# A change to a kernel

A Trainium2 kernel in raw Bass. Each change is traced through the code before it is run; then its result is given, and at the end why.

## The inputs

From the reference program:

~~~python
D_MODEL = 1024
BATCH = 1
SEQ = 256
DEPTH = 2
DEC_BATCH = 8
DEC_SEQ = 4
PAST_LEN = 2048
PAGE_SIZE = 128
N_A_LAYERS = DEPTH // 2
N_B_LAYERS = DEPTH - N_A_LAYERS
N_DENSE = (DEPTH + 1) // 2
N_MOE = DEPTH // 2
CONV_WIDTH = 31
N_HEADS = 16
HEAD_DIM = 64
N_KV_HEADS = 4
GROUP = N_HEADS // N_KV_HEADS
BLOCK = 64
TOP_N = 16
WINDOW = 512
CMP_HIDDEN = 2 * HEAD_DIM
FORCE_SCORE = 1e4
Q_BLOCK = 32
N_BUCKETS = 32
MAX_EXACT = N_BUCKETS // 2
MAX_DISTANCE = 128
D_FF = 2816
N_EXPERTS = 8
TOP_K_EXPERTS = 2
D_FF_EXPERT = 2816
KV_SLOTS = 6
PAGED_SLOTS = 4
EPS = 1e-6
NEG = -1e30
TINY = 1e-30
kernel_name = "yoco_conformer_conv_nsa_decoder_step"
~~~

The reference program's inputs, by name, type and shape:

~~~text
x_prompt: float32 [1, 256, 1024]
x_sample: float32 [8, 4, 1024]
cache_kv: float32 [160, 128, 4, 4, 64]
state_win_kv: float32 [8, 512, 2, 4, 64]
state_conv: float32 [1, 8, 30, 1024]
page_table: int32 [8, 16]
norm_mix: float32 [2, 1024]
norm_ffn: float32 [2, 1024]
norm_kv: float32 [1024]
norm_final: float32 [1024]
conv_w_pw1: float32 [1, 1024, 2048]
conv_b_pw1: float32 [1, 2048]
conv_w_dw: float32 [1, 31, 1024]
conv_b_dw: float32 [1, 1024]
conv_ln_g: float32 [1, 1024]
conv_ln_b: float32 [1, 1024]
conv_w_pw2: float32 [1, 1024, 1024]
conv_b_pw2: float32 [1, 1024]
w_kv: float32 [1024, 1536]
cmp_pos: float32 [2, 64, 64]
cmp_w1: float32 [2, 4096, 128]
cmp_w2: float32 [2, 128, 64]
nsa_w_in: float32 [1, 1024, 1072]
nsa_w_out: float32 [1, 1024, 1024]
rel_bias: float32 [32, 16]
ffn_w_gate: float32 [1, 1024, 2816]
ffn_w_up: float32 [1, 1024, 2816]
ffn_w_down: float32 [1, 2816, 1024]
moe_w_router: float32 [1, 1024, 8]
moe_w_gate: float32 [1, 8, 1024, 2816]
moe_w_up: float32 [1, 8, 1024, 2816]
moe_w_down: float32 [1, 8, 2816, 1024]
~~~

## The kernel

This version passes the check below. Parts that the changes do not touch are left out, as marked.

~~~python
import math
from contextlib import ExitStack
import numpy as np
import concourse.bass as bass
from concourse import mybir
F32 = mybir.dt.float32
I32 = mybir.dt.int32
ALU = mybir.AluOpType
ACT = mybir.ActivationFunctionType
AXX = mybir.AxisListType.X
P = 128
D = 1024
KD = D // P
TP, NB, TS = 256, 8, 4
TSN = NB * TS
T = TP + TSN
TILES = [(0, 128), (128, 128), (256, 32)]
PAST, PAGE, NPG, NPHYS = 2048, 128, 16, 160
CW = 31
NH, HD, NKV, G = 16, 64, 4, 4
KVC = NKV * HD
BLOCK, TOPN, WIN = 64, 16, 512
NBLK = PAST // BLOCK
NSB = NBLK + 1
NFREE = NBLK - 2
NBK = 32
DFF, FC = 2816, 22
NE = 8
GC = 3 * NH
EPS, NEG, TINY, FORCE = 1e-6, -1e30, 1e-30, 1e4
PAIRS = NB // 2
RING = 5
SLOT = 2048
MRING = 11
# ... lines 35 to 40 left out
TOE = 2 * P + P - 1
# ... lines 42 to 102 left out
def build(nc, a, out):
    ctx = ExitStack()
    with ctx:
        sem_names = {}
        def sem(name):
            if name not in sem_names:
                sem_names[name] = ctx.enter_context(nc.semaphore(name))
            return sem_names[name]
        base0 = ctx.enter_context(nc.sbuf_tensor("arena", [P, ARENA // 4], F32))
        cursor = [0]
        def view(off, *shape, parts=P):
# ... lines 114 to 119 left out
            kw = {names[i]: shape[i] for i in range(len(shape))}
            return v.rearrange(f"p ({' '.join(names)}) -> p {' '.join(names)}", **kw)
        def take(*shape, parts=P):
            off = cursor[0]
            cursor[0] += int(np.prod(shape))
            return view(off, *shape, parts=parts)
        ring = take(RING, SLOT)
        hT = take(KD, T)
        XNT = cursor[0]
        xnT = take(KD, T)
        OT = xnT
        vec = take(96 + 248)
        ident = take(P)
        ones = take(P)
        eps = take(1)
        rstd = take(T)
        KV0 = cursor[0]
        kv = take(3, 6 * KVC)
        QT0 = cursor[0]
        QT = take(KD, T)
        kcT = take(2, NB, NBLK)
        vc = take(NB, KVC, parts=NBLK)
        kcTp = take(2, 2, 4)
        SMALL0 = cursor[0]
        small = take(64)
        gsc = take(4)
        pagesI = base0[0:1, cursor[0]:cursor[0] + P].bitcast(I32)
        cursor[0] += P
        KT = take(2, 2, T)
        pbias = take(2)
        R1 = cursor[0]
        def phase():
            cursor[0] = R1
        kvflat = kv.rearrange("p a b -> p (a b)")
        NFP, NFS = KD * (CW - 1 + TP), KD * NB * (CW - 1 + TS)
        fullP = kvflat[:, 0:NFP].rearrange("p (c t) -> p c t", c=KD)
        fullS = kvflat[:, NFP:NFP + NFS].rearrange("p (c b t) -> p c b t", c=KD, b=NB)
# ... lines 157 to 162 stand in the diff
        w2d = take(2, HD)
        hid = take(2, P)
        chd = take(2, P)
        pz = take(2, P)
        tprod = take(KD, TSN)
        pageA = take(2, NPG, KVC)
        top_cmp = cursor[0]
        pageB = ring[:, 0:4, :].rearrange("p (s u) (n x) -> p s (u n) x", s=2, n=8)
        pw2w = pageA.rearrange("p s n x -> p (s n x)").rearrange("p (j k n) -> p j k n", j=4, k=KD)
        phase()
        w1 = take(2, 32, P)
        cursor[0] = R1 + HD * P
        xnat = take(3, D)
        scn = take(2, D, parts=120)
        vrow = take(3, P)
        assert cursor[0] <= R1 + 2 * HD * P
# ... lines 179 to 182 left out
        convo = take(3, D)
        Hf = take(FC, T)
        tail = Hf.rearrange("p a b -> p (a b)")[:, 4 * T:4 * T + KD * 240].rearrange("p (a b) -> p a b", a=KD)
# ... lines 186 to 189 left out
        ohs = take(WIN + TSN + NBLK)
        RB = take(P)
        rel4 = take(NH)
        lastb = take(1)
        ownt = take(4)
        maskn = take(PAIRS, TSN)
        maskw = take(4)
        rowh = take(NH)
        rowhalf = take(2)
        samekv = take(P)
        earlier = take(NFREE, NFREE)
        edge = take(NFREE)
        b31 = take(1)
# ... lines 203 to 205 left out
        maskc = take(2, 4)
        biasc = take(2, 4, NH)
        wr = take(KD, NE)
        before = take(P)
        flip = take(P)
        earl8 = take(64)
        erow = take(NE)
        ranked = take(3, NE - 1)
# ... lines 214 to 216 left out
        ohtoe = take(TOE, parts=NBK + 1)
        rel33 = take(NH, parts=NBK + 1)
        ohcp = take(8, P, parts=NBK)
        wgate = take(KD, GC)
        toe = take(TOE, parts=NH)
        rowt = take(PAIRS, P, parts=TSN)
# ... lines 223 to 333 left out
        ps = ctx.enter_context(nc.psum_tensor("ps", [P, 8, 512], F32))
# ... lines 335 to 337 left out
        MIX0, MIX1, FFN0, FFN1, KVN, FIN, BPW1, BDW, LNG, LNB, BPW2 = 0, 8, 16, 24, 32, 40, 48, 64, 72, 80, 88
# ... lines 339 to 341 left out
        def cols(w, c0, slot, n=256):
# ... lines 343 to 382 left out
        START = dict(pw1=0, ffn=8, down=30, kv=41, win=47, wout=51)
        assert START["wout"] + 4 == NPRE
        slot_used = sem("slot_used")
        BIAS_ROWS, QUERY_ROWS, FOLDS, BIASES, QUERIES, BLOCK_VALUES = range(1, 7)
# ... lines 387 to 415 left out
        def cmp_page(eng, name, dst, n, pg):
            src = a["cache_kv"][bass.ds(pg, 1), :, 0:2].rearrange("g l s k d -> (g l) s (k d)")
            eng.dma_start(dst[:, :, n, :], src).then_inc(sem(name), 16)
# ... lines 419 to 424 left out
        def kv_unit(eng, page, pr, u):
# ... lines 426 to 429 left out
            if pr == 0:
                eng.wait_ge(sem("projected"), BLOCK_KEYS)
# ... lines 432 to 439 left out
            if kt < 4:
                for n, pg in enumerate(pages):
                    row = base0[:, k0 + n * KVC:k0 + (n + 1) * KVC]
                    dst = bass.AP(tensor=row.tensor, offset=row.offset, ap=[list(row.ap[0]), [v0 - k0, 2], [1, KVC]])
                    src = a["cache_kv"][bass.ds(pg, 1), :, 2:4].rearrange("g l s k d -> (g l) s (k d)")
                    eng.dma_start(dst, src).then_inc(sem(key_sem(pr, u)), 16)
            else:
                w = a["state_win_kv"][2 * pr + b2].rearrange("(n l) s k d -> l n s (k d)", l=P)
                eng.dma_start(view(k0, 4, KVC), w[:, :, 0, :]).then_inc(sem(key_sem(pr, u)), 16)
                eng.dma_start(view(v0, 4, KVC), w[:, :, 1, :]).then_inc(sem(key_sem(pr, u)), 16)
        def vector_rows(eng, rows):
            for src, r0, j in rows:
                eng.dma_start(vrow[r0:r0 + src.shape[0], j, :], src).then_inc(sem("in_vec"), 16)
# ... lines 453 to 461 left out
        def _(sp):
            def weights(g0, g1):
                for g in range(g0, g1):
                    if g >= RING:
                        sp.wait_ge(slot_used, g - RING + 1)
                    s = g % RING
                    for dst, src in plan[g](ring[:, s, :]):
                        sp.dma_start(dst, src).then_inc(full[s], 16)
# ... lines 470 to 489 left out
            sp.wait_ge(slot_used, 8)
# ... lines 491 to 498 left out
            sp.wait_ge(sem("cmp_used"), NB - 1)
# ... lines 500 to 502 left out
            sp.wait_ge(sem("cmp_used"), NB)
# ... lines 504 to 515 left out
            def expert_slot(e, turn, k):
                slot = mslots[k % MRING]
                if k < 22:
# ... lines 519 to 521 left out
                    dst = slot.rearrange("p (k n) -> p k n", k=kn)
                else:
                    r0 = (k - 22) * 2 * P
                    src = a["moe_w_down"][0][e, r0:r0 + 2 * P, :].rearrange("e (k p) n -> p (e k) n", p=P)
                    dst = slot.rearrange("p (k n) -> p k n", k=2)
                sp.dma_start(dst, src).then_inc(mfull[k % MRING][0], 16)
            def expert_slots(e, turn, k0=0):
                for k in range(k0, 33):
                    last = k - MRING
                    if last < 0:
                        sp.wait_ge(slot_used, turn * 11 + (M0 + k - 10))
# ... lines 533 to 539 left out
            for k in range(MRING):
                if k < RING:
                    sp.wait_ge(slot_used, M0 + k - RING + 1)
# ... lines 543 to 553 left out
            for t, (t0, n) in enumerate(TILES):
                sp.wait_ge(sem("y_ready"), t + 1)
                dst = out["y_prompt"][0, t0:t0 + n] if t < 2 else out["y_sample"].rearrange("b t d -> (b t) d")
                sp.dma_start(dst, hN[0:n, t, :]).then_inc(sem("y_stored"), 16)
            sp.wait_ge(sem("y_stored"), 48)
        @block.gpsimd
        def _(gp):
# ... lines 561 to 564 left out
            gp.wait_ge(slot_used, START["pw1"] + 2)
# ... lines 566 to 582 left out
            gp.wait_ge(sem("cmp_used"), NB)
            nc.gpsimd.tensor_copy(tail.rearrange("p c (b r) -> p c b r", b=NB), fullS[:, :, :, TS:])\
              .then_inc(sem("tail_ready"), 1)
            gp.wait_ge(sem("convout_ready"), 3)
# ... lines 587 to 602 left out
            gp.dma_start(gam, bass.AP(tensor=gain.tensor, offset=gain.offset, ap=[[0, P], [1, D]])).then_inc(sem("gam_in"), 16)
# ... lines 604 to 618 left out
        def _(act):
            sc = nc.scalar
            link = Link(act, "act_chain")
            act.dma_start(ident, a["ident"]).then_inc(sem("in_ident"), 16)
            vector_rows(act, vectors_in)
            def norm(n, bank=0):
                act.wait_ge(sem("norm_sum"), n + 1)
                sc.activation(rstd, ps[:, bank, 0:T], ACT.Sqrt, scale=1.0 / D, bias=eps).then_inc(sem("norm_root"), 1)
            for c in range(KD):
                act.wait_ge(sem("x_ev"), c + 1)
                sc.activation(acc[:, c, :], hT[:, c, :], ACT.Square).then_inc(sem("norm_sq"), 1)
# ... lines 630 to 635 left out
            def weight_shared(kvi):
                act.wait_ge(sem(f"w1_in{kvi}"), 8 * 16)
                for r in range(2):
                    own, other = slice(64 * r, 64 * r + 64), slice(64 - 64 * r, 128 - 64 * r)
                    sc.activation(w1d[own, kvi, 32:HD], w1d[other, kvi, 0:32], ACT.Copy).then_inc(sem("w1_shared"), 1)
            for u in range(4):
                act.wait_ge(sem("pw1_scaled"), 2 * u + 1)
# ... lines 643 to 645 left out
                ins.then_inc(sem("gate_act"), 1)
# ... lines 647 to 653 left out
            def hidden_out(b):
                act.wait_ge(sem("cmp_used"), b + 1)
                bk = 2 * (b % 2)
                sc.activation(hid, ps[:, bk:bk + 2, 0:P], ACT.Copy).then_inc(sem("hid_ev"), 1)
            def hidden_act(b):
                act.wait_ge(sem("cmp_tr"), b + 1)
                h = ps[:, 4, 0:2 * P].rearrange("p (r s n k) -> p s k n r", r=2, s=2, k=NKV)
                for kvi in range(2):
                    ins = sc.activation(chd[:, kvi, :].rearrange("p (k n r) -> p k n r", k=NKV, r=2), h[:, kvi], ACT.Silu,
                                        bias=pbias[:, kvi:kvi + 1])
                ins.then_inc(sem("ch_ready"), 1)
            def blocks_out(b):
                act.wait_ge(sem("co_mm"), b + 1)
                sc.activation(kcT[:, :, b, :], ps[:, 5, 0:2 * NBLK].rearrange("p (a b) -> p a b", a=2), ACT.Copy)
                sc.activation(vc[:, b, :], ps[0:NBLK, 5, 256:256 + KVC], ACT.Copy).then_inc(sem("co_ev"), 1)
# ... lines 669 to 671 left out
            for j in range(4):
                q = slice(32 * j, 32 * j + 1)
                ins = sc.activation(pz[q], ps[q, 6:8, 0:P], ACT.Copy)
            ins.then_inc(sem("pz_ready"), 1)
            act.wait_ge(sem("pb_mm"), 1)
            sc.activation(pbias, ps[:, 5, 254:256], ACT.Copy).then_inc(sem("pb_ready"), 1)
            act.wait_ge(sem("pb_ready"), 1)
            hidden_act(0)
            blocks_out(0)
            for b in range(1, NB - 1):
                hidden_out(b)
                if b == NB - 2:
                    act.wait_ge(sem("ln_sum"), 1)
                    sc.activation(rstd, ps[:, 6, 0:T], ACT.Copy, scale=1.0 / D).then_inc(sem("ln_mean"), 1)
                hidden_act(b)
                blocks_out(b)
            act.wait_ge(sem("ln_sum"), 2)
            act.wait_ge(sem("ln_centred"), 2)
            sc.activation(rstd, ps[:, 7, 0:T], ACT.Sqrt, scale=1.0 / D, bias=eps).then_inc(sem("ln_root"), 1)
            for c in range(KD):
                if c % (KD // 2) == 0:
                    act.wait_ge(sem("ln_hat"), 1 + c // (KD // 2))
                sc.activation(xnT[:, c, :], acc[:, c, :], ACT.Silu, scale=vec[:, LNG + c:LNG + c + 1],
                              bias=vec[:, LNB + c:LNB + c + 1]).then_inc(sem("swish_ready"), 1)
            hidden_out(NB - 1)
            for kvi in range(2):
                act.dma_start(w1[:, kvi], a["cmp_w1"][kvi].rearrange("(l s d) h -> (l s) d h", s=2, d=32))\
# ... lines 699 to 740 stand in the diff
            act.dma_start(toe_dram, toe).then_inc(sem("toe_out"), 16)
            act.wait_ge(sem("toe_out"), 16)
# ... lines 743 to 756 stand in the diff
                              kv[:, t, 0:4 * KVC]).then_inc(sem("kvp_stored"), 16)
                act.dma_start(out["win_prompt"][0, t * P:(t + 1) * P].rearrange("t s k d -> t (s k d)"),
                              kv[:, t, 4 * KVC:]).then_inc(sem("stored_a"), 16)
            act.dma_start(out["kv_sample"].rearrange("b t s k d -> (b t) (s k d)"), kv[0:TSN, 2, 0:4 * KVC])\
               .then_inc(sem("stored_a"), 16)
            act.dma_start(out["win_sample"][:, WIN - TS:].rearrange("b t s k d -> b t (s k d)"),
                          kv[0:TSN, 2, 4 * KVC:]).then_inc(sem("stored_a"), 16)
            for s in range(2):
                act.wait_ge(sem("projected"), KEYS + s)
                sc.activation(KT[:, s], ps[:, 4 + 2 * s:6 + 2 * s, 0:T], ACT.Copy).then_inc(sem("kt_ev"), 1)
            act.wait_ge(sem("kvp_stored"), 32)
            for n in range(4):
                for s in range(2):
                    srcp = out["kv_prompt"][0][n * BLOCK:(n + 1) * BLOCK, s].rearrange("l k d -> l (k d)")
                    act.dma_start(cpbuf[:, s, n, :], shifted(srcp)).then_inc(sem("cp_in"), 16)
            for j in range(4):
                act.wait_ge(slot_used, START["win"] + j + 1)
                bk = 2 * (j % 4)
                sc.activation(QT[:, 2 * j:2 * j + 2, :], ps[:, bk:bk + 2, 0:T], ACT.Copy, scale=HD ** -0.5)\
                  .then_inc(sem("q_ev"), 1)
            act.wait_ge(sem("projected"), GATES)
            sc.activation(gateP[:, 0:2, :], ps[:, 0:2, 0:GC], ACT.Sigmoid)
            sc.activation(gateP[0:TSN, 2, :], ps[0:TSN, 2, 0:GC], ACT.Sigmoid).then_inc(sem("gate_ready"), 1)
            def keys_out():
                for q in range(2):
                    s = slice(64 * q, 64 * q + 64)
                    ins = sc.activation(kcTp[s, :, q, :], ps[s, 4, 0:8].rearrange("p (a b) -> p a b", a=2), ACT.Copy)
                return ins
            act.wait_ge(sem("kct_zero"), 1)
            sc.activation(small[:, 6:7], ident[:, 0:1], ACT.Silu)
            act.wait_ge(sem("projected"), BLOCK_PARTS)
            sc.activation(part, ps[:, 0, 0:P], ACT.Copy).then_inc(sem("pch_ready"), 1)
            act.wait_ge(sem("projected"), BLOCK_HIDDEN)
            sc.activation(chid, ps[:, 1, 0:16], ACT.Silu, bias=pbias[:, 0:1])
            sc.activation(chidV, ps[:, 1, 16:32].rearrange("p (k n) -> p k n", k=NKV).unsqueeze(2).to_broadcast([P, NKV, NH, 4]),
                          ACT.Silu, bias=pbias[:, 1:2]).then_inc(sem("pch_ready"), 1)
            act.wait_ge(sem("projected"), BLOCK_KEYS)
# ... lines 794 to 803 left out
            def pa_turned(i):
                w, nk = i % 2, P * (i % 2 + 1)
                act.wait_ge(sem("pa_tr"), i + 2)
                sc.activation(PTp[:, w].rearrange("p (q i) c -> p q (i c)", q=2)[:, :, 0:2 * nk],
                              ps[:, 4:6, 0:2 * nk], ACT.Copy).then_inc(sem("pa_pt"), 1)
# ... lines 809 to 815 left out
            sc.activation(PTc, ps[0:64, 6, 0:2 * P].rearrange("p (a b) -> p a b", a=2), ACT.Copy).then_inc(sem("pa_pt"), 1)
# ... lines 817 to 827 left out
            for pr in range(PAIRS):
# ... lines 829 to 839 left out
                for c in range(5):
# ... lines 841 to 843 left out
                    dst = PTa[:, 4 * c:4 * c + 4, :] if c < 4 else PTb
# ... lines 845 to 865 left out
            def rows_in(n):
                act.wait_ge(sem("xt_mm"), n)
                sc.activation(XeT, ps[:, 0:2, :].rearrange("p a (b c) -> p (a b) c", c=P), ACT.Copy).then_inc(sem("xe_ev"), 1)
# ... lines 869 to 875 left out
            def experts(turn):
                for u in range(11):
# ... lines 878 to 880 left out
                    sc.activation(ee[:, u % 2], ps[:, 2 + u % 2, 0:2 * P], ACT.Silu).then_inc(sem("gu_exp"), 1)
                rows_in(turn + 2)
                next_rows(turn + 2)
                act.wait_ge(slot_used, turn * 11 + (M0 + 11))
                act.wait_ge(sem("y_put"), y_before(turn))
                sc.activation(Ye, ps[:, 4:6, :].rearrange("p a b -> p (a b)"), ACT.Copy).then_inc(sem("y_ev"), 1)
# ... lines 887 to 889 left out
            def fewer(n, turn, ng):
                def columns_in(u):
                    c0, cn = hcol(ng, u), hrow(ng, u) // 2
                    act.wait_ge(sem("ht_mm"), n * 11 + (u + 1))
                    sc.activation(HT[:, c0:c0 + cn], ps[:, 7, 64:64 + cn], ACT.Copy).then_inc(sem("ht_ev"), 1)
# ... lines 895 to 904 left out
                act.wait_ge(slot_used, turn * 11 + (M0 + 11))
                act.wait_ge(sem("y_put"), y_before(turn))
                y = Ye[:, 0:ng * 256].rearrange("p (g c) -> p g c", g=ng)
                sc.activation(y, ps[:, 4:4 + ng, 0:256], ACT.Copy).then_inc(sem("y_ev"), 1)
# ... lines 909 to 938 left out
        def _(dve):
# ... lines 940 to 950 left out
            for c in range(KD):
                dve.wait_ge(sem("x_mm"), c + 1)
                v.tensor_copy(hT[:, c, :], ps[:, 1 + c % 4, 0:T]).then_inc(sem("x_ev"), 1)
                v.tensor_scalar(xnT[:, c, :], ps[:, 1 + c % 4, 0:T], vec[:, MIX0 + c:MIX0 + c + 1], None, ALU.mult)\
                 .then_inc(sem("norm_out"), 1)
            def norm_tail(n):
                dve.wait_ge(sem("norm_root"), n + 1)
                link(v.reciprocal(rstd, rstd))
                for c in range(KD):
                    col = NORM[n] + c
                    v.scalar_tensor_tensor(out=xnT[:, c, :], in0=hT[:, c, :], scalar=vec[:, col:col + 1],
                                           in1=rstd, op0=ALU.mult, op1=ALU.mult).then_inc(sem("norm_out"), 1)
            def norm(n, sq):
                for c in (slice(0, KD // 2), slice(KD // 2, KD)):
                    v.tensor_tensor(sq[:, c, :], hT[:, c, :], hT[:, c, :], ALU.mult).then_inc(sem("norm_sq"), 1)
                norm_tail(n)
            dve.wait_ge(sem("norm_root"), 1)
            link(v.reciprocal(rstd, rstd))
            value = acc[:, KD - 2:, :]
            pair = rstd.unsqueeze(1).to_broadcast([P, 2, T])
            def glu(u):
                bk = 4 * (u % 2)
                e = e0[:, u % 2]
                dve.wait_ge(slot_used, START["pw1"] + 2 * u + 2)
                v.tensor_tensor(e, ps[:, bk + 2:bk + 4, 0:T], pair, ALU.mult).then_inc(sem("pw1_scaled"), 1)
                v.tensor_tensor(value, ps[:, bk:bk + 2, 0:T], pair, ALU.mult).then_inc(sem("pw1_scaled"), 1)
                dve.wait_ge(sem("pw1_scaled"), 2 * u + 2)
                dve.wait_ge(sem("gate_act"), u + 1)
# ... lines 979 to 988 left out
            def taps(u, w0, w1_):
                dve.wait_ge(sem("pw1_ev"), u + 1)
                for w in range(w0, w1_):
                    for c in (2 * u, 2 * u + 1):
                        o, f = acc[:, c, 0:TP], fullP[:, c, w:w + TP]
                        tap = vec[:, TAP + 8 * w + c:TAP + 8 * w + c + 1]
                        if w == 0:
                            ins = v.tensor_scalar(o, f, tap, vec[:, BDW + c:BDW + c + 1], ALU.mult, ALU.add)
# ... lines 997 to 1012 left out
            v.memset(small[:, 1:2], 0.0).then_inc(sem("conv_done"), 1)
            dve.wait_ge(sem("tail_acc"), CW + 1)
            dve.wait_ge(sem("ln_mean"), 1)
            halves = (slice(0, KD // 2), slice(KD // 2, KD))
            every = rstd.unsqueeze(1).to_broadcast([P, KD // 2, T])
            for c in halves:
                link(v.tensor_tensor(acc[:, c, :], acc[:, c, :], every, ALU.subtract))
                v.tensor_tensor(sqc[:, c, :], acc[:, c, :], acc[:, c, :], ALU.mult).then_inc(sem("ln_centred"), 1)
            dve.wait_ge(sem("ln_root"), 1)
            link(v.reciprocal(rstd, rstd))
            for c in halves:
                v.tensor_tensor(acc[:, c, :], acc[:, c, :], every, ALU.mult).then_inc(sem("ln_hat"), 1)
            for j in range(4):
                dve.wait_ge(sem("pw2_mm"), j + 1)
                for c in range(2):
                    cc = 2 * j + c
                    ins = v.scalar_tensor_tensor(out=hT[:, cc, :], in0=ps[:, 2 * j + c, 0:T],
# ... lines 1030 to 1050 stand in the diff
                                             in1=rstd, op0=ALU.mult, op1=ALU.mult)
            ins.then_inc(sem("prepared"), 1)
            for kvi in range(2):
                c0 = 80 * kvi
                first, second = (ident[:, c:c + 16].rearrange("p (b k) -> p k b", k=NKV) for c in (c0, c0 + 32))
# ... lines 1056 to 1065 stand in the diff
            dve.wait_ge(sem("q_ev"), 4)
            qv = QT[:, :, TP:T].rearrange("p (a g) (b t) -> p a g b t", a=2, b=NB)
            for q in range(2):
                for pr in range(2):
                    s = slice(64 * q, 64 * q + 64)
                    for b in range(2):
                        v.tensor_copy(Qbd[s, 4 * b:4 * b + 4, pr, q],
                                      qv[s, pr, :, 4 * b:4 * b + 4].rearrange("p g b t -> p b g t"))
            for pr in range(PAIRS):
                dve.wait_ge(sem("projected"), GATE_ROWS)
                tmp = small[:, 16:64].rearrange("p (h b) -> p h b", h=NH)
                link(v.tensor_tensor(tmp, ps[:, 6, pr * GC:(pr + 1) * GC].rearrange("p (h b) -> p h b", h=NH),
                                     rowh.unsqueeze(2).to_broadcast([P, NH, 3]), ALU.mult))
                link(v.tensor_reduce(gateS[:, pr, :], tmp.rearrange("p h b -> p b h"), AXX, ALU.add))
            v.memset(small[:, 0:1], 0.0).then_inc(sem("prepared"), 1)
            dve.wait_ge(sem("projected"), BLOCK_KEYS)
            link(v.tensor_reduce(ofhead, ident[0:64, 0:64].rearrange("p (h n) -> p h n", n=4), AXX, ALU.add))
# ... lines 1083 to 1087 left out
            ins.then_inc(sem("prepared"), 1)
            def blocks_in():
                dve.wait_ge(sem("pa_qk"), 1)
                link(v.tensor_tensor(Pc, ps[:, 6, 0:P].rearrange("p (t h n) -> p t h n", t=2, n=4),
                                     biasc.rearrange("p t n h -> p t h n"), ALU.add))
                link(v.tensor_reduce(mc, Pc, AXX, ALU.max))
                v.tensor_tensor(Pc, Pc, mc.unsqueeze(3).to_broadcast([P, 2, NH, 4]), ALU.subtract)                 .then_inc(sem("pa_max"), 1)
            def blocks_out():
                dve.wait_ge(sem("pa_exp"), 1)
                link(v.tensor_tensor(Pc, Pc, maskc.unsqueeze(2).to_broadcast([P, 2, NH, 4]), ALU.mult))
                link(v.tensor_reduce(cs, Pc, AXX, ALU.add))
                link(v.tensor_scalar(cs, cs, TINY, None, ALU.max))
                link(v.reciprocal(cs, cs))
                link(v.tensor_tensor(cs, cs, gateP[:, 0:2, :].rearrange("p t (h n) -> p t h n", n=3)[:, :, :, 0], ALU.mult))
                v.tensor_tensor(Pc, Pc, cs.unsqueeze(3).to_broadcast([P, 2, NH, 4]), ALU.mult).then_inc(sem("pa_p"), 1)
# ... lines 1103 to 1134 left out
            v.memset(small[:, 5:6], 0.0).then_inc(sem("prompt_done"), 1)
# ... lines 1136 to 1160 left out
            for pr in range(PAIRS):
# ... lines 1162 to 1173 left out
                v.tensor_tensor(Sx[:, NS:NS + 4], Sx[:, NS:NS + 4], maskw, ALU.add).then_inc(sem("s_ev"), 1)
# ... lines 1175 to 1205 left out
                for q in range(2):
                    s = slice(64 * q, 64 * q + 64)
                    for a2 in range(2):
                        dst = OT[s, 4 * a2:4 * a2 + 4, pr * 8 + TP:pr * 8 + TP + 8].rearrange("p g (b t) -> p g b t", b=2)
                        ins = v.tensor_copy(dst, ov[s, a2, q])
                ins.then_inc(sem("ot_ev"), 1)
            for j in range(4):
                dve.wait_ge(slot_used, START["wout"] + j + 1)
# ... lines 1214 to 1287 left out
            def experts(e, turn):
                for u in range(11):
# ... lines 1290 to 1292 left out
                    if u == 0:
                        dve.wait_ge(slot_used, turn * 11 + M0)
# ... lines 1295 to 1333 left out
        def _(pe):
            mm, tr = nc.tensor.matmul, nc.tensor.transpose
# ... lines 1336 to 1339 left out
            tr(ps[:, 7, 256:380], vrow[0:124, 2, :], ident[0:124, 0:124]).then_inc(sem("vec_mm"), 1)
            pe.wait_ge(sem("in_x"), 3 * 16)
            for c in range(KD):
                if c >= 4:
                    pe.wait_ge(sem("norm_out"), c - 3)
# ... lines 1345 to 1347 left out
            def norm_sums(n, sq, bank=0):
                for c in range(KD):
                    if n == 0:
                        pe.wait_ge(sem("norm_sq"), c + 1)
                    elif c % (KD // 2) == 0:
                        pe.wait_ge(sem("norm_sq"), KD + 2 * (n - 1) + 1 + c // (KD // 2))
                    ins = mm(ps[:, bank, 0:T], ones, sq[:, c, :], start=(c == 0), stop=(c == KD - 1))
                ins.then_inc(sem("norm_sum"), 1)
            fresh = []
            def operand(k):
                if fresh:
                    pe.wait_ge(sem(fresh[0][0]), fresh[0][1] + k + 1)
                    if k == KD - 1:
                        fresh.clear()
            def norm(n, sq, bank=0):
                norm_sums(n, sq, bank)
                fresh.append(("norm_out", KD * n))
            fresh.append(("norm_out", 0))
            def slot(g):
                s, n = need[g]
                pe.wait_ge(full[s], n)
                return ring[:, s, :]
            def cols_view(s):
                return s.rearrange("p (k n) -> p k n", k=KD)
            def linear(w, c, dst, rhs):
                for k in range(KD):
                    operand(k)
                    ins = mm(dst, w[:, k, c * P:(c + 1) * P], rhs[:, k, :], start=(k == 0), stop=(k == KD - 1))
                return ins
            def gated(name, g0, units, first, second):
                for u in range(units):
                    if u >= 2:
                        pe.wait_ge(sem(name + "_ev"), u - 1)
                    bk = 4 * (u % 2)
                    for j, off in enumerate((first, second)):
                        w = cols_view(slot(g0 + 2 * u + j))
                        for c in range(2):
                            ins = linear(w, c, ps[:, bk + off + c, 0:T], xnT)
                        ins.then_inc(slot_used, 1)
# ... lines 1387 to 1392 left out
            for u in range(4):
                if u >= 2:
                    pe.wait_ge(sem("pw1_scaled"), 2 * (u - 1))
                bk = 4 * (u % 2)
                for j, off in enumerate((0, 2)):
                    w = cols_view(slot(START["pw1"] + 2 * u + j))
                    for c in range(2):
                        if u == 1 and off + c == 1:
                            pe.wait_ge(sem("prefix_ev"), KD)
                        if u == 1 and off + c == 3:
                            pe.wait_ge(sem("norm_root"), 1)
                        ins = linear(w, c, ps[:, bk + off + c, 0:T], xnT)
                        if c:
                            ins.then_inc(slot_used, 1)
# ... lines 1407 to 1415 left out
            pe.wait_ge(sem("pw1_scaled"), 6)
            bufs = [pageA, pageB]
            def hidden(b, d0, d1):
                if d0 == 0:
                    name, before = ("cmp_in0", 0) if b == 0 else ("cmp_inB", b // 2) if b % 2 else ("cmp_inA", b // 2 - 1)
                    pe.wait_ge(sem(name), (before + 1) * NPG * 16)
# ... lines 1422 to 1436 left out
            def project(b):
                pe.wait_ge(sem("ch_ready"), b + 1)
                if b:
                    pe.wait_ge(sem("co_ev"), b)
                for pr in range(2):
                    for q in range(2):
                        k = 2 * pr + q
                        mm(ps[64 * q:64 * q + 64, 5, pr * NBLK:(pr + 1) * NBLK], w2d[:, 0, :],
                           chd[:, 0, k * NBLK:(k + 1) * NBLK], start=True, stop=True)
                        ins = mm(ps[0:NBLK, 5, 256 + k * HD:256 + (k + 1) * HD], chd[:, 1, k * NBLK:(k + 1) * NBLK],
                                 w2d[:, 1, :], start=True, stop=True)
                ins.then_inc(sem("co_mm"), 1)
            hidden(0, 0, HD)
            pe.wait_ge(sem("pw1_scaled"), 8)
# ... lines 1451 to 1458 left out
            for b in range(1, NB):
# ... lines 1460 to 1466 left out
                if b == NB - 1:
                    hidden(b, 24, 40)
                    project(b - 1)
# ... lines 1470 to 1475 left out
                else:
                    hidden(b, 24, 48)
                    project(b - 1)
                    hidden(b, 48, HD)
                if b == NB - 2:
                    pe.wait_ge(sem("conv_done"), 1)
                    pe.wait_ge(sem("tail_acc"), CW + 1)
                    for c in range(KD):
                        ins = mm(ps[:, 6, 0:T], ones, acc[:, c, :], start=(c == 0), stop=(c == KD - 1))
                    ins.then_inc(sem("ln_sum"), 1)
            fresh.append(("swish_ready", 0))
            pe.wait_ge(sem("pw2_in"), 4 * 16)
            for j in range(4):
                if j == 1:
                    pe.wait_ge(sem("hid_ev"), NB)
                if j == 2:
                    pe.wait_ge(sem("co_ev"), NB - 1)
# ... lines 1493 to 1516 stand in the diff
                for kk in range(2):
                    for c in range(KD):
# ... lines 1519 to 1549 stand in the diff
                    for t, (t0, n) in enumerate(TILES):
                        c0 = (2 + 2 * s) * KVC + pr * P
                        ins = tr(ps[:, 4 + 2 * s + pr, t0:t0 + n], kv[0:n, t, c0:c0 + P], ident[0:n, 0:n])
                ins.then_inc(sem("projected"), 1)
            pe.wait_ge(sem("prepared"), QUERY_ROWS)
            for j in range(4):
                if j == 2:
                    pe.wait_ge(sem("kt_ev"), 2)
                w = cols_view(slot(START["win"] + j))
                for c in range(2):
                    for k in range(KD):
                        ins = mm(ps[:, 2 * j + c, 0:T], w[:, k, c * P:(c + 1) * P], xnQ[:, k, :], start=(k == 0), stop=(k == KD - 1))
                ins.then_inc(slot_used, 1)
            pe.wait_ge(sem("q_ev"), 2)
            for t, (t0, n) in enumerate(TILES):
                for k in range(KD):
                    ins = mm(ps[0:n, t, 0:GC], xnQ[:, k, t0:t0 + n], wgate[:, k, :], start=(k == 0), stop=(k == KD - 1))
            ins.then_inc(sem("projected"), 1)
            pe.wait_ge(sem("gate_ready"), 1)
            for pr in range(PAIRS):
                mm(ps[:, 6, pr * GC:(pr + 1) * GC], rowt[:, pr, :], gateP[0:TSN, 2, :], start=True, stop=True)\
                    .then_inc(sem("projected"), 1)
# ... lines 1572 to 1580 left out
            ins.then_inc(sem("projected"), 1)
            pe.wait_ge(sem("prepared"), FOLDS)
# ... lines 1583 to 1585 left out
            ins.then_inc(sem("projected"), 1)
# ... lines 1587 to 1593 left out
            ins.then_inc(sem("projected"), 1)
            pe.wait_ge(sem("pco_ev"), 1)
            pe.wait_ge(sem("prepared"), QUERIES)
# ... lines 1597 to 1652 left out
            pe.wait_ge(sem("prepared"), BLOCK_VALUES)
# ... lines 1654 to 1672 left out
            def block_sums(pr):
                pe.wait_ge(sem("pc_ready"), 2 * pr + 1)
                mm(ps[:, 6, 32:32 + NBLK], samekv, Pcs, start=True, stop=True).then_inc(sem("imp_mm"), 1)
# ... lines 1676 to 1701 left out
            def outputs_turned(pr):
                pe.wait_ge(sem("o_ready"), pr + 1)
                tr(ps[:, 6, P:2 * P], Od.rearrange("p a d -> p (a d)"), ident).then_inc(sem("ot_mm"), 1)
# ... lines 1705 to 1766 left out
            for j in range(4):
# ... lines 1768 to 1770 left out
                ins.then_inc(slot_used, 1 if j < 3 else 1 + M0 - NPRE)
# ... lines 1772 to 1779 left out
            def rows_turned(t):
                t0, n = TILES[t]
# ... lines 1782 to 1822 left out
            def experts(turn):
                pe.wait_ge(sem("xe_ev"), turn + 1)
                for u in range(11):
                    pe.wait_ge(sem("gu_ev"), turn * 11 + (u + 1))
                    bk = 2 + u % 2
                    for j in range(2):
                        w = [wide(turn, u, j, k) for k in range(KD)]
                        for c in range(2):
                            dst = ps[:, bk, (2 * j + c) * P:(2 * j + c + 1) * P]
# ... lines 1832 to 1837 left out
                for k in range(11):
# ... lines 1839 to 1843 left out
                    ins.then_inc(slot_used, 1)
# ... lines 1845 to 1848 left out
            def fewer(n, turn, ng):
# ... lines 1850 to 1869 left out
                for u in range(11):
                    pe.wait_ge(sem("gu_ev"), turn * 11 + (u + 1))
                    bk = 2 + u % 2
                    pair = [[], []]
# ... lines 1874 to 1902 left out
                for k in range(11):
# ... lines 1904 to 1914 left out
                    ins.then_inc(slot_used, 1)
# ... lines 1916 to 1945 left out
~~~

## The check

Each version is built for the chip and then run in the instruction-level simulator with its race detector on. The run must end, and the outputs must be finite and agree with the reference within bounds. A version can fail by a data race, a semaphore race, a deadlock, NaN or inf, wrong values, a read of memory that it has not written, or a refusal by the build. The simulator fills memory that was never written with NaN and refuses most reads of bytes that still belong to an earlier tile.

## Change 1, to the kernel above

~~~diff
--- before.py
+++ after.py
@@ -157,6 +157,7 @@
         sqc = xnT
         acc = QT
         e0 = KT
+        rk = small[:, 2:5]
         phase()
         w1d = take(2, HD, P)
         posd = take(HD)
@@ -699,42 +700,45 @@
                    .then_inc(sem("w1p_in"), 16)
                 act.dma_start(w2[:, kvi, :], a["cmp_w2"][kvi]).then_inc(sem("w1p_in"), 16)
             act.wait_ge(sem("pw2_mm"), 4)
-            for dst, name in [(ohs, "oh_smp"), (lastb, "last_bucket"), (ownt, "own_token"), (maskw, "mask_win"),
-                              (rowh, "row_head"), (rowhalf, "row_half"), (samekv, "same_kv"), (flip, "flip"),
-                              (ohtoe, "oh_toe"), (rel33[0:NBK, :], "rel_bias"),
-                              (before, "before"), (earl8, "earlier8"), (erow, "expert_row"), (ranked.rearrange("p a b -> p (a b)"), "places"), (edge, "rank_edge")]:
-                act.dma_start(dst, a[name]).then_inc(sem("in_att"), 16)
-            for dst, name in [(maskn, "mask_new"), (rowt, "row_token"), (earlier, "earlier"), (ohcp, "oh_cmp_p"),
-                              (maskc, "mask_cmp_p")]:
-                act.dma_start(dst, a[name].rearrange("p (a b) -> p a b", a=dst.shape[1])).then_inc(sem("in_att"), 16)
-            for t in range(4):
-                act.dma_start(rel4[32 * t:32 * t + 32, :], a["rel_bias"]).then_inc(sem("in_att"), 16)
-            act.dma_start(wgate, a["nsa_w_in"][0][:, D:D + GC].rearrange("(k p) n -> p k n", p=P))\
-               .then_inc(sem("in_att"), 16)
-            act.dma_start(wr, a["moe_w_router"][0].rearrange("(k p) n -> p k n", p=P)).then_inc(sem("in_att"), 16)
-            norm(1)
             hidden_act(NB - 1)
-            def tails_out(j):
+            act.wait_ge(sem("norm_out"), 2 * KD)
+            for c in (slice(0, KD // 2), slice(KD // 2, KD)):
+                sc.activation(xnT[:, c, :], hT[:, c, :], ACT.Square).then_inc(sem("norm_sq"), 1)
+            blocks_out(NB - 1)
+            norm(1, 6)
+            for j in range(3):
                 act.wait_ge(sem("convo_mm"), j + 1)
-                n, bk = (30 if j == 0 else 120), (2, 6, 2)[j]
+                n, bk = (30 if j == 0 else 120), (4, 6, 4)[j]
                 sc.activation(convo[0:n, j, :], ps[0:n, bk:bk + 2, :].rearrange("p a b -> p (a b)"), ACT.Copy)\
                   .then_inc(sem("convout_ready"), 1)
-            tails_out(0)
-            tails_out(1)
-            blocks_out(NB - 1)
-            tails_out(2)
             for u in range(11):
-                act.wait_ge(slot_used, START["ffn"] + 2 * u + 2)
-                if u >= 2:
-                    act.wait_ge(sem("ffn_ev"), u - 1)
-                bk = 4 * (u % 2)
-                sc.activation(e0[:, u % 2], ps[:, bk:bk + 2, 0:T], ACT.Silu).then_inc(sem("gate_act"), 1)
+                act.wait_ge(sem("pw1_scaled"), 8 + 2 * u + 1)
+                sc.activation(e0[:, u % 2], e0[:, u % 2], ACT.Silu).then_inc(sem("gate_act"), 1)
+                if u == 0:
+                    for dst, name in [(ohs, "oh_smp"), (lastb, "last_bucket"), (ownt, "own_token"), (maskw, "mask_win"),
+                                      (rowh, "row_head"), (rowhalf, "row_half"), (samekv, "same_kv"), (flip, "flip"),
+                                      (ohtoe, "oh_toe"), (rel33[0:NBK, :], "rel_bias"),
+                                      (before, "before"), (earl8, "earlier8"), (erow, "expert_row"), (ranked.rearrange("p a b -> p (a b)"), "places"), (edge, "rank_edge")]:
+                        act.dma_start(dst, a[name]).then_inc(sem("in_att"), 16)
+                    for dst, name in [(maskn, "mask_new"), (rowt, "row_token"), (earlier, "earlier"), (ohcp, "oh_cmp_p"),
+                                      (maskc, "mask_cmp_p")]:
+                        act.dma_start(dst, a[name].rearrange("p (a b) -> p a b", a=dst.shape[1])).then_inc(sem("in_att"), 16)
+                    for t in range(4):
+                        act.dma_start(rel4[32 * t:32 * t + 32, :], a["rel_bias"]).then_inc(sem("in_att"), 16)
+                    act.dma_start(wgate, a["nsa_w_in"][0][:, D:D + GC].rearrange("(k p) n -> p k n", p=P))\
+                       .then_inc(sem("in_att"), 16)
+                    act.dma_start(wr, a["moe_w_router"][0].rearrange("(k p) n -> p k n", p=P)).then_inc(sem("in_att"), 16)
             act.wait_ge(sem("zero_made"), 1)
             for b in range(NE, 3 * NE):
                 act.dma_start(yg_dram[b * P:(b + 1) * P, :], zero).then_inc(sem("y_put"), 16)
             for b in SMALL:
                 act.dma_start(yg_dram[b * P + CAPS[b]:(b + 1) * P, :], zero[0:P - CAPS[b]]).then_inc(sem("y_put"), 16)
-            norm(2)
+            for c in range(KD):
+                act.wait_ge(sem("h_ready"), c + 1)
+                sc.activation(xnT[:, c, :], hT[:, c, :], ACT.Copy, scale=vec[:, KVN + c:KVN + c + 1]).then_inc(sem("norm_out"), 1)
+            for c in (slice(0, KD // 2), slice(KD // 2, KD)):
+                sc.activation(acc[:, c, :], hT[:, c, :], ACT.Square).then_inc(sem("norm_sq"), 1)
+            norm(2, 7)
             act.wait_ge(sem("projected"), TOEPLITZ)
             sc.activation(toe, ps[0:NH, 3, 0:TOE], ACT.Copy).then_inc(sem("toe_ev"), 1)
             act.wait_ge(sem("toe_ev"), 1)
@@ -743,14 +747,20 @@
             skew = bass.AP(tensor=toe_dram.tensor, offset=0, ap=[[1, P], [TOE, NH], [1, 2 * P]])
             act.wait_ge(sem("stored"), 48)
             act.dma_start(Tflip, skew).then_inc(sem("toe_in"), 16)
+            act.wait_ge(sem("rk_mm"), 1)
+            sc.activation(rk[:, 0:2], ps[:, 7, 420:422], ACT.Copy)
+            link(sc.activation(rk[0:TSN, 2:3], ps[0:TSN, 7, 422:423], ACT.Copy))
             for j in range(6):
                 act.wait_ge(slot_used, START["kv"] + j + 1)
                 bk = 4 * (j % 2)
-                sc.activation(kv[:, 0:2, j * KVC:(j + 1) * KVC], ps[:, bk:bk + 2, 0:KVC], ACT.Copy)
+                own = slice(j * KVC, (j + 1) * KVC)
+                for t in range(2):
+                    sc.activation(kv[:, t, own], ps[:, bk + t, 0:KVC], ACT.Copy, scale=rk[:, t:t + 1])
                 for r in range(4):
                     c0 = j * KVC + r * HD
                     ins = sc.activation(kv[0:TSN, 2, c0:c0 + HD], ps[32 * r:32 * r + 32, bk + 2, 0:HD], ACT.Copy)
-                ins.then_inc(sem("kv_ev"), 1)
+                link(ins)
+                sc.activation(kv[0:TSN, 2, own], kv[0:TSN, 2, own], ACT.Copy, scale=rk[0:TSN, 2:3]).then_inc(sem("kv_ev"), 1)
             act.wait_ge(sem("kv_ev"), 6)
             for t in range(2):
                 act.dma_start(out["kv_prompt"][0, t * P:(t + 1) * P].rearrange("t s k d -> t (s k d)"),
@@ -1030,21 +1040,32 @@
                                                  scalar=vec[:, BPW2 + cc:BPW2 + cc + 1], in1=hT[:, cc, :],
                                                  op0=ALU.add, op1=ALU.add)
                 link(ins)
-            norm(1, acc)
+                for c in (2 * j, 2 * j + 1):
+                    v.tensor_scalar(acc[:, c, :], hT[:, c, :], vec[:, FFN0 + c:FFN0 + c + 1], None, ALU.mult)\
+                     .then_inc(sem("norm_out"), 1)
+            dve.wait_ge(sem("norm_root"), 2)
+            link(v.reciprocal(rstd, rstd))
             for u in range(11):
+                e, bk, own = e0[:, u % 2], 4 * (u % 2), Hf[:, 2 * u:2 * u + 2, :]
+                dve.wait_ge(slot_used, START["ffn"] + 2 * u + 2)
+                v.tensor_tensor(e, ps[:, bk:bk + 2, 0:T], pair, ALU.mult).then_inc(sem("pw1_scaled"), 1)
+                v.tensor_tensor(own, ps[:, bk + 2:bk + 4, 0:T], pair, ALU.mult).then_inc(sem("pw1_scaled"), 1)
+                dve.wait_ge(sem("pw1_scaled"), 8 + 2 * u + 2)
                 dve.wait_ge(sem("gate_act"), 4 + u + 1)
-                e, bk = e0[:, u % 2], 4 * (u % 2)
-                v.tensor_tensor(Hf[:, 2 * u:2 * u + 2, :], e, ps[:, bk + 2:bk + 4, 0:T], ALU.mult)\
-                 .then_inc(sem("ffn_ev"), 1)
-            dve.wait_ge(slot_used, START["down"] + 11)
-            link(v.tensor_tensor(hT, hT, ps[:, :, 0:T], ALU.add))
+                v.tensor_tensor(own, own, e, ALU.mult).then_inc(sem("ffn_ev"), 1)
             dve.wait_ge(sem("in_att"), 26 * 16)
             v.memset(rel33[NBK:NBK + 1, :], NEG)
             v.tensor_tensor(RB.rearrange("p (b h t) -> p b h t", b=2, h=NH),
                             rel4.unsqueeze(1).unsqueeze(3).to_broadcast([P, 2, NH, 4]),
                             ownt.unsqueeze(1).unsqueeze(1).to_broadcast([P, 2, NH, 4]), ALU.mult)\
              .then_inc(sem("prepared"), 1)
-            norm(2, acc)
+            dve.wait_ge(slot_used, START["down"] + 11)
+            for c in range(KD):
+                v.tensor_tensor(hT[:, c, :], hT[:, c, :], ps[:, c, 0:T], ALU.add).then_inc(sem("h_ready"), 1)
+            dve.wait_ge(sem("norm_root"), 3)
+            v.reciprocal(rstd, rstd).then_inc(sem("rstd_ready"), 1)
+            dve.wait_ge(sem("rstd_ready"), 1)
+            dve.wait_ge(sem("h_ready"), KD)
             dve.wait_ge(sem("stored"), 48)
             for c in range(KD):
                 ins = v.scalar_tensor_tensor(out=xnQ[:, c, :], in0=hT[:, c, :], scalar=vec[:, MIX1 + c:MIX1 + c + 1],
@@ -1056,10 +1077,10 @@
                 ins = v.tensor_tensor(fold[:, kvi, :].rearrange("p (k b) -> p k b", k=NKV), first, second, ALU.add)
             ins.then_inc(sem("prepared"), 1)
             dve.wait_ge(sem("projected"), BLOCK_BIAS)
-            v.tensor_copy(b31, ps[:, 5, 0:1])
+            v.tensor_copy(b31, ps[:, 3, TOE + 8 * NH:TOE + 8 * NH + 1])
             mneg = small[:, 8:16].rearrange("p (a b) -> p a b", a=2)
             link(v.tensor_scalar(mneg, maskc, -1.0, -NEG, ALU.add, ALU.mult))
-            link(v.tensor_tensor(biasc, ps[:, 4, 0:8 * NH].rearrange("p (a b c) -> p a b c", a=2, b=4),
+            link(v.tensor_tensor(biasc, ps[:, 3, TOE:TOE + 8 * NH].rearrange("p (a b c) -> p a b c", a=2, b=4),
                                  mneg.unsqueeze(3).to_broadcast([P, 2, 4, NH]), ALU.add))
             v.memset(Qbd, 0.0).then_inc(sem("prepared"), 1)
             dve.wait_ge(sem("prepared"), BIASES)
@@ -1493,24 +1514,40 @@
                 for c in range(2):
                     ins = linear(pw2w[:, j], c, ps[:, 2 * j + c, 0:T], xnT)
                 ins.then_inc(sem("pw2_mm"), 1)
-            norm(1, acc)
+            pe.wait_ge(sem("norm_out"), KD + 6)
             turned(NB - 1)
-            for c in range(KD):
-                ins = tr(ps[0:30, 2 + c // 4, (c % 4) * P:(c % 4 + 1) * P], fullP[:, c, TP:TP + 30], ident)
-            ins.then_inc(sem("convo_mm"), 1)
-            pe.wait_ge(sem("tail_ready"), 1)
-            for j in range(2):
-                if j == 1:
-                    project(NB - 1)
-                    pe.wait_ge(sem("convout_ready"), 1)
+            fresh.append(("norm_out", KD))
+            def tails(j):
                 for c in range(KD):
-                    bk = 6 - 4 * j + c // 4
-                    ins = tr(ps[0:120, bk, (c % 4) * P:(c % 4 + 1) * P],
-                             tail[:, c, 120 * j:120 * j + 120], ident)
+                    bk = 6 - 2 * j + c // 4
+                    ins = tr(ps[0:120, bk, (c % 4) * P:(c % 4 + 1) * P], tail[:, c, 120 * j:120 * j + 120], ident)
                 ins.then_inc(sem("convo_mm"), 1)
-            pe.wait_ge(sem("convout_ready"), 3)
-            pe.wait_ge(sem("co_ev"), NB)
-            gated("ffn", START["ffn"], 11, 0, 2)
+            for u in range(11):
+                if u == 1:
+                    pe.wait_ge(sem("convout_ready"), 3)
+                elif u:
+                    pe.wait_ge(sem("pw1_scaled"), 8 + 2 * (u - 1))
+                bk = 4 * (u % 2)
+                for j in range(2):
+                    w = cols_view(slot(START["ffn"] + 2 * u + j))
+                    for c in range(2):
+                        ins = linear(w, c, ps[:, bk + 2 * j + c, 0:T], acc)
+                        if c:
+                            ins.then_inc(slot_used, 1)
+                        if u == 0 and j == 0 and c == 0:
+                            project(NB - 1)
+                            norm_sums(1, xnT, 6)
+                        elif u == 0 and j == 0:
+                            pe.wait_ge(sem("co_ev"), NB)
+                            for k in range(KD):
+                                ins = tr(ps[0:30, 4 + k // 4, (k % 4) * P:(k % 4 + 1) * P], fullP[:, k, TP:TP + 30], ident)
+                            ins.then_inc(sem("convo_mm"), 1)
+                        elif u == 0 and c == 0:
+                            pe.wait_ge(sem("norm_root"), 2)
+                            pe.wait_ge(sem("tail_ready"), 1)
+                            tails(0)
+                            pe.wait_ge(sem("convout_ready"), 1)
+                            tails(1)
             pe.wait_ge(sem("ffn_ev"), 11)
             for k in range(11):
                 w = slot(START["down"] + k).rearrange("p (k n) -> p k n", k=2)
@@ -1519,31 +1556,37 @@
                         ins = mm(ps[:, c, 0:T], w[:, kk, c * P:(c + 1) * P], Hf[:, 2 * k + kk, :],
                                  start=(k == 0 and kk == 0), stop=(k == 10 and kk == 1))
                 ins.then_inc(slot_used, 1)
-            norm_sums(2, acc)
-            pe.wait_ge(sem("in_att"), 26 * 16)
-            pe.wait_ge(sem("prepared"), BIAS_ROWS)
-            mm(ps[0:NH, 3, 0:TOE], rel33, ohtoe, start=True, stop=True).then_inc(sem("projected"), 1)
-            for j in range(8):
-                mm(ps[:, 4, j * NH:(j + 1) * NH], ohcp[:, j, :], rel33[0:NBK, :], start=True, stop=True)
-            mm(ps[:, 5, 0:1], RB, lastb, start=True, stop=True).then_inc(sem("projected"), 1)
             fresh.append(("norm_out", 2 * KD))
             for j in range(6):
-                if j == 1:
-                    pe.wait_ge(sem("prepared"), BIASES)
                 if j >= 2:
                     pe.wait_ge(sem("kv_ev"), j - 1)
                 w = cols_view(slot(START["kv"] + j))
                 bk = 4 * (j % 2)
-                for t, (t0, n) in enumerate(TILES[:2]):
-                    for k in range(KD):
-                        operand(k)
-                        mm(ps[0:n, bk + t, 0:KVC], xnT[:, k, t0:t0 + n], w[:, k, :],
-                           start=(k == 0), stop=(k == KD - 1))
+                for k in range(KD):
+                    operand(k)
+                    if j == 0 and k == 0:
+                        pe.wait_ge(sem("h_ready"), 2)
+                    for t, (t0, n) in enumerate(TILES[:2]):
+                        mm(ps[0:n, bk + t, 0:KVC], xnT[:, k, t0:t0 + n], w[:, k, :], start=(k == 0), stop=(k == KD - 1))
+                    if j == 1 and k == 4:
+                        pe.wait_ge(sem("rstd_ready"), 1)
+                        for t, (t0, n) in enumerate(TILES):
+                            ins = mm(ps[0:n, 7, 420 + t:421 + t], rstd[:, t0:t0 + n], ident[:, 0:1], start=True, stop=True)
+                        ins.then_inc(sem("rk_mm"), 1)
                 for k in range(KD):
                     for r in range(4):
                         ins = mm(ps[32 * r:32 * r + 32, bk + 2, 0:HD], xnT[:, k, TP:T], w[:, k, HD * r:HD * (r + 1)],
                                  start=(k == 0), stop=(k == KD - 1), skip_group_check=True)
                 ins.then_inc(slot_used, 1)
+                if j == 0:
+                    norm_sums(2, acc, 7)
+                    pe.wait_ge(sem("in_att"), 26 * 16)
+                    pe.wait_ge(sem("prepared"), BIAS_ROWS)
+                    mm(ps[0:NH, 3, 0:TOE], rel33, ohtoe, start=True, stop=True)
+                    for c in range(8):
+                        mm(ps[:, 3, TOE + c * NH:TOE + (c + 1) * NH], ohcp[:, c, :], rel33[0:NBK, :], start=True, stop=True)
+                    mm(ps[:, 3, TOE + 8 * NH:TOE + 8 * NH + 1], RB, lastb, start=True, stop=True).then_inc(sem("projected"), 2)
+            pe.wait_ge(sem("prepared"), BIASES)
             pe.wait_ge(sem("kv_ev"), 6)
             for s in range(2):
                 for pr in range(2):
~~~

### Trace

1. Hunks in order.
 - `rk = small[:, 2:5]`: a new name for three columns.
 - ACT, FFN part: attention loads move behind FFN unit 0. ACT makes norm 1's squares into `xnT` and reads the sum from bank 6. Tails use banks 4, 6, 4. Silu runs in place on `e0`.
 - ACT, KV part: ACT writes `xnT` = hT × gain after `h_ready`, squares into `acc`, and takes norm 2 from bank 7.
 - ACT, evacuation: `rk` comes from bank 7 columns 420:423 and scales `kv`.
 - DVE: `acc` = hT × FFN0 gain, FFN scaled by `pair`, RB moved earlier, hT added per chunk, `rstd_ready` added, biases read from bank 3.
 - PE: projection and tails are interleaved into FFN unit 0. The toe, bias and b31 products all go to bank 3 with one increment of 2, and `rk` products are added.

2. `norm_out` count. It holds 8 after the x part. The pw2 loop on DVE adds 8, giving 16. ACT adds 8 after `h_ready`, giving 24. PE's `fresh` bases are KD = 8 and 2*KD = 16. ACT's first KV increment needs `h_ready`, which DVE issues after its own eight, so the two producers are ordered. `norm_sq` is 8, then 10, then 12; `norm_sums(1)` waits 9 and 10, `norm_sums(2)` waits 11 and 12. All agree.

3. Does DVE overwrite `acc` while ACT's swish still reads it? pw2's first `linear` waits `swish_ready` up to 8, and DVE writes `acc` only after `pw2_mm`. Does ACT's Square overwrite `xnT` under pw2? ACT has waited `pw2_mm` 4 and then `norm_out` 16, so PE's reads have ended.

4. Banks 4 and 5 before `turned(NB - 1)`. `pe.wait_ge(sem("norm_out"), KD + 6)` means trips j = 0..2 have been read, that is banks 0 to 5. hidden_act reads bank 4, and `project` waits `ch_ready` 8 and writes bank 5. Banks 0 and 1 of unit 0 are free by the same count, and `hid_ev` NB was waited earlier for 2 and 3.

5. Cycle check in unit 0.
 - ACT: hidden_act(7), `norm_out` 16, squares, blocks_out(7) waiting `co_mm` 8, norm waiting `norm_sum` 2.
 - PE: linear c=0, project(7), norm_sums into bank 6, linear c=1, then `co_ev` 8.
 - Each wait listed, apart from `norm_out` 16, which DVE raises in its pw2 loop, is fed by something earlier on the other queue. Bank 6 is free, since operand k=7 needed `norm_out` 16.

6. Tails. The 30-row product goes to banks 4,5 after `co_ev`. tails(0) goes to 6,7 after `norm_root` 2, when ACT's sqrt has read bank 6. tails(1) goes to 4,5 after `convout_ready` 1. ACT's `(4, 6, 4)[j]` matches, and unit 1 waits `convout_ready` 3. `tail` covers Hf columns 1152 to 3071, rows 4 to 10. DVE first writes row 4 in unit 2, after `slot_used` 14, when PE has passed the tails; matmuls complete in program order, as the Trainium skill's TensorE page states.

7. FFN loop.
 - Unit 0: DVE waits `slot_used` 10, then scaled counts 9 and 10; ACT waits 9.
 - Unit 2: PE waits 10, meaning banks 0–3 were read by both unit-0 multiplies.
 - Unit 10: PE waits 26, unit 8.
 - `own` is read back after `pw1_scaled` 8+2u+2, a semaphore wait rather than the drain.
 - `e` of u-2 is last read by DVE itself, ahead of unit u-1's multiply into `own`, whose `pw1_scaled` count DVE has waited for, and ACT's turn was waited by `gate_act`. Silu(gate·rstd)·up·rstd is the same value as before.
 - `down` starts at `ffn_ev` 11, when all banks have been read.

8. Attention loads: 15 + 5 + 4 + 2 = 26, as waited. They only move later than the `pw2_mm` wait. The RB step on DVE waits 26*16, and ACT issues those loads in unit 0, with no dependence on RB.

9. KV trip 0. PE's first writes are banks 0 and 1: operand 0 implies `h_ready` 1, and `h_ready` 2 is waited. Bank 2 follows k = 7, so `norm_out` 24 and hence `h_ready` 8. Bank 7 for norm_sums and bank 3 come later still. Trip 1 uses 4, 5, 6, also released. Trip 2 waits `kv_ev` 1.

10. `rk`. PE waits `rstd_ready`, which follows `norm_root` 3, so ACT has read bank 7. With ident column 0 moving, the output row m is rstd[0, m]; all rstd rows are equal. Tiles give columns 420, 421, 422. ACT waits `rk_mm`, and `link` precedes use. Trip 1 has no `kv_ev` wait, so no cycle. Printed users of `small` take 0, 1, 5, 6, 8:16 and 16:64; other uses are in left-out lines. The sample scaling reads after `link(ins)`.

11. Bank 3 packing. TOE = 2*128+127 = 383; bias takes 383:511, b31 takes 511:512: exactly 512 fp32. Every product starts and stops alone, so clearing bits keeps the earlier data. The increment of 2 satisfies TOEPLITZ and BLOCK_BIAS if they are 1 and 2, the counts given by the two old increments at the same place.

12. Who reads bank 3? ACT copies `ps[0:NH, 3, 0:TOE]` after TOEPLITZ, and DVE reads columns 383:512 of all partitions after BLOCK_BIAS. They share quadrant 0 and no printed semaphore orders them. The skill's PSUM page says that even two reads collide if simultaneous. Do they overlap? DVE must first pass `norm_root` 3, the reciprocal, `stored` 48, eight xnQ operations and the folds; roughly 4 µs after norm_root. ACT goes straight from its sqrt to the toe wait, and PE's short bank 3 products directly follow norm_sums. ACT's read should end well before DVE's begins. No data is written by either, so values cannot differ in the simulator, but a detector judging bank sharing by order alone would object.

13. Later reuse: PE waits `BIASES` and `kv_ev` 6 before KT and bank 3's next write in the query part. ACT's toe copy precedes its kv evacuations, so `kv_ev` 6 covers it. QT (`acc`) is overwritten only after norm_sums(2).

14. Counts, banks and values close on the printed lines. The riskiest access is the unordered ACT/DVE reading of bank 3, separated in time by DVE's xnQ loop; as reads only, it is not expected to be reported. The riskiest new write, KV's bank 1, is closed by `pe.wait_ge(sem("h_ready"), 2)`. The forecast is a pass, with a bank conflict as the main alternative.

Verdict before the run: it passes the check (chance of passing: 68 in 100).

### Result

The version failed with a data race.

~~~text
PsumBankConflict: PSUM bank conflict (core 0): DVE READ(ps) and the earlier Activation READ(ps) both use PSUM bank 3, partitions 0-31, and nothing orders them: the earlier instruction is Activation instruction #179 and engine DVE is only synchronized with Activation instructions through #178.
Prior Instruction I-4416 : ACT Activation wait:S[projected]>=1 out=[dt.float32@arena_set+48499:[[52992, 16], [1, 383]]] in=[dt.float32@ps_set+1536:[[4096, 16], [1, 383]], 0, 1, 0] func=ActivationFunctionType.Copy  update:S[toe_ev]++1
Current Instruction I-6158 : DVE TensorCopy wait:S[projected]>=2 out=[dt.float32@arena_set+51525:[[52992, 128], [1, 1]]] in=[dt.float32@ps_set+2047:[[4096, 128], [1, 1]]] 
~~~

## Trying a fix

Step 12 found this pair: DVE I-6158 reads ps+2047, bank 3 column 511, into `b31`; ACT I-4416, instruction #179, is the 383-column toe copy, and DVE is synchronized only through #178. DVE needs `toe_ev` 1, which that copy raises, before `b31` and `biasc`.

~~~diff
--- before.py
+++ after.py
@@ -1078,4 +1078,5 @@
             ins.then_inc(sem("prepared"), 1)
             dve.wait_ge(sem("projected"), BLOCK_BIAS)
+            dve.wait_ge(sem("toe_ev"), 1)
             v.tensor_copy(b31, ps[:, 3, TOE + 8 * NH:TOE + 8 * NH + 1])
             mneg = small[:, 8:16].rearrange("p (a b) -> p a b", a=2)
~~~

`toe_ev` rises when ACT's copy completes, so both DVE reads of bank 3 follow it. No cycle appears: the copy needs only `norm_sum` and `projected`, and PE reaches those before its `BIASES` wait. The bank packing stays. The remaining risk is a fault that the first hid, such as a left-out user of columns 2 to 4 of `small`, or a later conflict in the KV trips. A pass is likelier. Chance of passing: 80 in 100.

The patched version passed the check.

The run confirms that `toe_ev` 1 closes the reported conflict, and the check found no further fault; the patched version was not run on a chip. The patch cures the fault and keeps the packing, giving up only a possible overlap of the two reads. A DVE wait for `kv_ev` 1 there would order them too, later. "the copy needs only `norm_sum` and `projected`" is false: ACT's queue first waits `zero_made` and `h_ready`, among others. DVE issues all eight `h_ready` increments before the new wait, so they close no cycle; the line that raises `zero_made` is left out, and there only the run shows that no deadlock follows.

## Why change 1 failed

The deciding rule is the Trainium skill's PSUM page: two engines on one bank and 32-partition quadrant at once collide, reads against reads included. Before the change, bias and b31 stood in banks 4 and 5, so DVE's reads met no toe copy in bank 3. On a chip, an overlap would raise `PSUM_COLLISION` and mostly give wrong data; whether the two reads overlap in time there was not run.

The trace in hindsight. Step 12 found the pair and stated the rule, including that two reads collide. It then went wrong with "ACT's read should end well before DVE's begins", which rests on an estimate of "roughly 4 µs" for DVE's work. That estimate orders nothing: no printed line feeds DVE's `stored`, `norm_root` or `projected` waits from the toe copy. The step even wrote that a detector judging by order would object, and step 14 still treated the unordered reads as unlikely to be reported.

"values cannot differ in the simulator" does not help either, since the check fails on an unordered bank conflict whatever the values.

Step 13's point that `kv_ev` 6 covers the toe copy holds for PE's later write, not for DVE's read.

To carry over. When a change packs results for two reading engines into one PSUM bank, look for a semaphore that orders their reads by bank and quadrant; disjoint columns, read-only access or an estimate of time does not order them.
